# A change to a kernel

A Trainium2 kernel in raw Bass. Each change is traced through the code before it is run; then its result is given, and at the end why.

## The inputs

From the reference program:

~~~python
D_MODEL = 1024
BATCH = 1
SEQ = 256
DEPTH = 2
CHUNK = 64
N_META = 16
Q_BLOCK = 128
N_MIXERS = 2
MLA_HEADS = 16
MLA_Q_RANK = 384
MLA_KV_RANK = 256
MLA_NOPE = 64
MLA_ROPE = 32
MLA_V = 64
MLA_QK = MLA_NOPE + MLA_ROPE
ROPE_THETA = 10000.0
GLA_HEADS = 4
GLA_DK = D_MODEL // 2 // GLA_HEADS
GLA_DV = D_MODEL // GLA_HEADS
GLA_GATE_RANK = 16
GLA_TAU = 16.0
N_GROUPS = 4
EXPERTS_PER_GROUP = 8
N_EXPERTS = N_GROUPS * EXPERTS_PER_GROUP
TOP_K = 2
D_EXPERT = 256
EPS = 1e-6
N_MLA_LAYERS = (DEPTH + 1) // 2
N_GLA_LAYERS = DEPTH // 2
MLA_IN = MLA_Q_RANK + MLA_KV_RANK + MLA_ROPE
GLA_NK = GLA_HEADS * GLA_DK
GLA_NV = GLA_HEADS * GLA_DV
GLA_IN = 2 * GLA_NK + GLA_NV + GLA_GATE_RANK + GLA_NV
kernel_name = "hybrid_mla_gla_hmoe_streaming"
_drawn_inputs = setup_inputs
def setup_inputs(seed: int = 0) -> dict:
    key = jax.random.key(seed)
    ks = iter(jax.random.split(key, 40))
    f32 = jnp.float32
    def dense(shape, fan_in):
        return jax.random.normal(next(ks), shape, f32) * (fan_in ** -0.5)
    def gain(shape):
        return 1.0 + 0.01 * jax.random.normal(next(ks), shape, f32)
    def bias(shape, s):
        return s * jax.random.normal(next(ks), shape, f32)
    nm, ng = N_MLA_LAYERS, N_GLA_LAYERS
    return {
        "x": jax.random.normal(next(ks), (BATCH, SEQ, D_MODEL), f32),
        "meta_tokens": jax.random.normal(next(ks), (N_META, D_MODEL), f32),
        "norm_mix": gain((DEPTH, D_MODEL)),
        "norm_ffn": gain((DEPTH, D_MODEL)),
        "mla_w_in": dense((nm, D_MODEL, MLA_IN), D_MODEL),
        "mla_g_q": gain((nm, MLA_Q_RANK)),
        "mla_w_uq": dense((nm, MLA_Q_RANK, MLA_HEADS * MLA_QK), MLA_Q_RANK),
        "mla_g_kv": gain((nm, MLA_KV_RANK)),
        "mla_w_ukv": dense((nm, MLA_KV_RANK, MLA_HEADS * (MLA_NOPE + MLA_V)), MLA_KV_RANK),
        "mla_g_qn": gain((nm, MLA_QK)),
        "mla_g_kn": gain((nm, MLA_QK)),
        "mla_w_o": dense((nm, MLA_HEADS * MLA_V, D_MODEL), MLA_HEADS * MLA_V),
        "gla_w_in": dense((ng, D_MODEL, GLA_IN), D_MODEL),
        "gla_w_gate_up": dense((ng, GLA_GATE_RANK, GLA_NK), GLA_GATE_RANK),
        "gla_b_gate": bias((ng, GLA_NK), 0.1),
        "gla_g_out": gain((ng, GLA_DV)),
        "gla_w_o": dense((ng, GLA_NV, D_MODEL), GLA_NV),
        "moe_w_rg": dense((DEPTH, D_MODEL, N_GROUPS), D_MODEL),
        "moe_b_rg": bias((DEPTH, N_GROUPS), 0.01),
        "moe_w_re": dense((DEPTH, D_MODEL, N_EXPERTS), D_MODEL),
        "moe_b_re": bias((DEPTH, N_EXPERTS), 0.01),
        "moe_w_gate": dense((DEPTH, N_EXPERTS, D_MODEL, D_EXPERT), D_MODEL),
        "moe_w_up": dense((DEPTH, N_EXPERTS, D_MODEL, D_EXPERT), D_MODEL),
        "moe_w_down": dense((DEPTH, N_EXPERTS, D_EXPERT, D_MODEL), D_EXPERT),
    }
def setup_inputs(seed=0):
    import zlib
    import numpy as np
    out = dict(_drawn_inputs(seed))
    spreads = {}
    factors = {'mla_g_q': 5.239,
     'mla_g_kn': 3.108,
     'gla_g_out': 81.321,
     'moe_b_re': 3.875,
     'moe_b_rg': 2.756}
    for name, (base, spread) in spreads.items():
        noise = np.random.default_rng([zlib.crc32(name.encode()), seed]).standard_normal(out[name].shape)
        drawn = base * np.exp(spread * noise) if base else spread * noise
        out[name] = __import__('jax').numpy.asarray(drawn.astype(out[name].dtype))
    for name, factor in factors.items():
        out[name] = (out[name] * factor).astype(out[name].dtype)
    return out
~~~

## The kernel

This version passes the check below. Parts that the changes do not touch are left out, as marked.

~~~python
from contextlib import ExitStack
import numpy as np
import concourse.bass as bass
from concourse import mybir
F32 = mybir.dt.float32
BF16 = mybir.dt.bfloat16
I32 = mybir.dt.int32
ALU = mybir.AluOpType
ACT = mybir.ActivationFunctionType
AX = mybir.AxisListType
P = 128
D = 1024
KD = D // P
SEQ, META = 256, 16
POS = META + SEQ
CHUNK = 64
COL = [META, META + P, 0]
WID = [P, P, META]
QUAD = 32
EPS = 1e-6
HEADS, NOPE, ROPE, VD = 16, 64, 32, 64
# ... lines 22 to 27 left out
GH, GDK, GDV, GRANK, TAU = 4, 128, 256, 16, 16.0
SUB = 32
NSUB = SEQ // SUB
NG, EPG, NE, FE = 4, 8, 32, 256
SLOTS = 32
GE = 4
GROUPS = NE // GE
OFF = 1000.0
COMBINE = [0, 1, 7, 3, 4, 2]
# ... lines 37 to 42 stand in the diff
    parts, at, w = [], {}, 0
    def put(name, a):
        nonlocal w
        full = np.zeros((P, a.shape[1]), np.float32)
# ... lines 47 to 59 left out
    put("quads", (pr % QUAD < META).astype(np.float32)[:, None])
# ... lines 61 to 63 left out
    pos = np.stack([COL[0] + pr, COL[1] + pr, np.minimum(pr % QUAD, META - 1)], 1).astype(np.float32)
# ... lines 65 to 68 left out
    put("causal", np.concatenate([(col[None, :] <= (COL[i] + pr)[:, None]) for i in (0, 1)], 1))
# ... lines 70 to 85 left out
def build(nc, a, out, ctx):
# ... lines 87 to 96 left out
    ident, before, ones = c("ident"), c("before"), c("ones")
# ... lines 98 to 112 left out
    SLOT = [mem[:, i * PART:(i + 1) * PART] for i in range(NSLOT)]
# ... lines 114 to 155 left out
    hid, hidT = take(2, P), take(2, P)
    GT = [take(POS), take(POS)]
# ... lines 158 to 160 left out
    ysb = hflat[:, KD * P:KD * P + D]
# ... lines 162 to 191 left out
    oT = hT
# ... lines 193 to 211 left out
    gr = take(2, D)
# ... lines 213 to 222 left out
    ps = ctx.enter_context(nc.psum_tensor("ps", [P, 8, 512], F32))
    names = """in_x0 in_x1 in_meta w_z0 w_z1 in_c in_moe in_rows w_q w_kv w_out w_gqk w_gv w_gr
        act_link dve_link pool_link zeroed consts
        rows_squared rows_rstd spread_ok rstd_ok xn_act xn_turned hT_ok
# ... lines 227 to 237 stand in the diff
     rows_squared, rows_rstd, spread_ok, rstd_ok, xn_act, xn_turned, hT_ok,
# ... lines 239 to 249 stand in the diff
            self.rows = sem(f"{tag}_rows")
            self.rows_in = sem(f"{tag}_rows_in")
            self.turn = sem(f"{tag}_turn")
            self.turned = sem(f"{tag}_turned")
            self.read = sem(f"{tag}_read")
# ... lines 255 to 258 left out
            self.ya, self.yd = sem(f"{tag}_ya"), sem(f"{tag}_yd")
            self.comb = sem(f"{tag}_comb")
            self.add = sem(f"{tag}_add")
            self.seen = sem(f"{tag}_seen") if looped else None
    FAST = GroupSems("fast", False)
# ... lines 264 to 268 left out
    def rep3(ap, n):
        return ap.unsqueeze(3).to_broadcast([*ap.shape, n])
    def over(ap, n):
        return ap.unsqueeze(1).to_broadcast([ap.shape[0], n, ap.shape[1]])
# ... lines 273 to 287 stand in the diff
    N_ROWS = 2 * MASK_ROWS
    wz = ring[:, 0:KD * (ZA + ZB)].rearrange("p (k n) -> p k n", k=KD)
    o_q = KD * (ZA + ZB)
    wq = ring[:, o_q:o_q + 3 * HEADS * QK].rearrange("p (k n) -> p k n", k=3)
# ... lines 292 to 298 left out
    wmo, wqk, wv, wrr, wgo = (SLOT[i].rearrange("p (k n) -> p k n", k=KD) for i in (2, 0, 1, 2, 0))
    HK = KD // 2
    PARTS = 3 * GROUPS
# ... lines 302 to 304 left out
    WHALF = [r.rearrange("p (e n) -> p e n", e=GE) for r in HALVES]
    DHALF = [r.rearrange("p (e k n) -> p e k n", e=GE, k=2) for r in HALVES]
# ... lines 307 to 311 left out
    def read_by(l, q):
        p, m = divmod(q, 2)
        g, t = divmod(p, 3)
        return 6 * (GROUPS * l + g) + 2 * t + m + 1
# ... lines 316 to 321 left out
        earlier = [(m, q) for m in range(l + 1) for q in range(PARTS) if (m < l or q <= p) and q % RING == p % RING]
# ... lines 323 to 343 left out
    JOBS = [("lr", 0, "dve", 5), ("q", 0, "dve", 7), ("s", 0, "act", 6)] + [("q", n, "dve", n - 1) for n in range(1, GH)]
# ... lines 345 to 360 left out
    def overflow(eng, l):
        eng.wait_ge(flag_ok, l + 1)
        return eng.value_load(flag[0:1, l:l + 1], min_val=0, max_val=1) != 0
    def settled(eng, l):
        eng.wait_ge(moe_done, l + 1)
    @block.sync
    def _(sp):
        sp.dma_start(cst[:, 0:P], a["const"][:, 0:P]).then_inc(in_x0, 16)
        sp.dma_start(h[0], a["x"][0, 0:P, :]).then_inc(in_x0, 16)
        sp.dma_start(h[1], a["x"][0, P:SEQ, :]).then_inc(in_x1, 16)
        for wz_, done in ((0, w_z0), (1, w_z1)):
            sp.dma_start(wz[:, HK * wz_:HK * (wz_ + 1), :],
                         a["mla_w_in"][0].rearrange("(p k) n -> p k n", k=KD)[:, HK * wz_:HK * (wz_ + 1), :]).then_inc(done, 16)
        sp.dma_start(cst[:, P:BW], a["const"][:, P:BW]).then_inc(in_c, 16)
        sp.dma_start(wq, a["mla_uq"].rearrange("p (k n) -> p k n", k=3)).then_inc(w_q, 16)
        sp.dma_start(wkv, a["mla_ukv"].rearrange("p (k n) -> p k n", k=2)).then_inc(w_kv, 16)
# ... lines 377 to 380 left out
        sp.dma_start(wmo, a["mla_o"].rearrange("p (k n) -> p k n", k=KD)).then_inc(w_out, 16)
        sp.dma_start(late[:, :], a["late"]).then_inc(in_moe, 16)
        sp.dma_start(wgu, a["gate_up"]).then_inc(in_moe, 16)
        sp.dma_start(causal, a["const"][:, BW:CW]).then_inc(in_moe, 16)
# ... lines 385 to 389 left out
        def load_half(l, q):
            p, m = divmod(q, 2)
            done = {2 * PARTS - 4: up_landed, 2 * PARTS - 2: half_landed}.get(q, landing(l, p)[0])
            sp.dma_start(HALVES[place(l, q)], source(l, p // 3, p % 3)[:, m * HALF:(m + 1) * HALF]).then_inc(done, 16)
        def load_part(l, p):
            first = place(l, 2 * p)
            sp.dma_start(mem[:, first * HALF:first * HALF + PART], source(l, p // 3, p % 3)).then_inc(landing(l, p)[0], 16)
        def experts(l, first):
            for halves, wait in first:
                sp.wait_ge(*wait)
                for q in halves:
                    if len(halves) > 1 and not split(l, q // 2):
                        if q % 2 == 0:
                            load_part(l, q // 2)
                    else:
                        load_half(l, q)
            done = sum(len(halves) for halves, _ in first)
            for p in range(done // 2, PARTS):
                if split(l, p):
                    for q in (2 * p, 2 * p + 1):
                        if q >= done:
                            sp.wait_ge(FAST.read, read_by(l, q - NHALF[l]))
                            load_half(l, q)
                else:
                    sp.wait_ge(FAST.read, read_by(l, 2 * p + 1 - NHALF[l]))
                    load_part(l, p)
            with sp.If(overflow(sp, l)):
                K = OVER[l]
                sp.wait_ge(FAST.read, read_by(l, 2 * PARTS - 1))
                with sp.Fori(0, ROUNDS) as r:
                    with sp.Fori(0, GROUPS) as g:
                        for t in range(3):
                            sp.dma_start(SLOT[t], source(l, g, t)).then_inc(over_landed[l][t], 16)
                        sp.wait_ge(K.read, 6 * GROUPS * r + 6 * g + 6)
                        sp.sem_inc(K.seen, 1)
# ... lines 425 to 444 stand in the diff
        pool.memset(h[2], 0.0).then_inc(zeroed, 1)
        pool.memset(vtm[:, 0, 0:2, :], 0.0).then_inc(zeroed, 1)
        pool.memset(eps_b, EPS).then_inc(consts, 1)
# ... lines 448 to 486 left out
        for hp in range(HEADS // 2):
            pool.wait_ge(r_ready, hp + 1)
            if hp >= 2:
                pool.wait_ge(pv_done, hp - 1)
            pool.tensor_copy(rib[hp % 2].rearrange("p i (m f) -> p i m f", m=2), rep3(ri[hp % 2], VD)).then_inc(r_spread, 1)
        pool.wait_ge(moe_done, 1)
# ... lines 493 to 497 left out
        for j in range(1, 4):
            ins = pool.tensor_copy(rstd[QUAD * j:QUAD * (j + 1), 2:3], rstd[0:QUAD, 2:3])
# ... lines 500 to 509 left out
        for t in range(2):
            pool.wait_ge(g_osq, t + 1)
            link(pool.tensor_scalar(gos[:, t], gos[:, t], EPS, None, ALU.add))
            pool.tensor_tensor(gor[:, t], gos[:, t], half_root[:, 0:1].to_broadcast([P, GH]), ALU.pow).then_inc(g_orstd, 1)
    @block.tensor
    def _(pe):
        def norm(n):
            for i in ORDER[n]:
                pe.wait_ge(*H_DONE[n][i])
                turn(i, h[i].rearrange("p (q k) -> p k q", k=KD))
        def turn(i, src):
            for k in range(KD):
                R = WID[i]
# ... lines 523 to 529 stand in the diff
                    ahead(i)
                for b in range(2):
                    for k in range(KD):
                        if (i, b, k) == (1, 0, 2):
                            for t in ORDER[n][:-1]:
                                pe.wait_ge(*H_DONE[n][t])
                                turn(t, h[t].rearrange("p (q k) -> p k q", k=KD))
                        if (i, b, k) == (1, 0, 6):
                            pe.wait_ge(hT_ok, NB[n] + NORM_TILES[n] - 1)
                            pe.wait_ge(in_moe, IN_MOE)
                            logits(l, 5, COL[2] if NT[l] == 3 else META, COL[1])
                        if (i, b, k) == (1, 1, 2):
                            pe.wait_ge(lg_copied, l + 1)
                            pe.wait_ge(*HALF_ADDED[l])
# ... lines 544 to 550 stand in the diff
            pe.wait_ge(*H_DONE[n][1])
            turn(1, h[1].rearrange("p (q k) -> p k q", k=KD))
            pe.wait_ge(*xn_ready(n, 0))
            pe.wait_ge(sel_ok, 3 * l + 2)
            gathered(early, range(FILL[l]), True)
            pe.wait_ge(hT_ok, NB[n] + NORM_TILES[n])
            logits_by_token(l, 1)
            gathered(early, range(FILL[l], KD), True)
            for _ in range(BUSY[l]):
                pe.transpose(ps[:, 4, 0:P], ident, ident)
        def logits_turned(tiles):
            for i in tiles:
                mm = pe.transpose(ps[0:WID[i], 6, (NG + NE) * i:(NG + NE) * (i + 1)],
                                  lgT[0:NG + NE, COL[i]:COL[i] + WID[i]], ident[0:NG + NE, 0:NG + NE])
            mm.then_inc(lg_turned, 1)
        def logits_by_token(l, i):
            for k in range(KD):
                mm = pe.matmul(ps[:, 6, (NG + NE) * i:(NG + NE) * (i + 1)], hT[:, k, COL[i]:COL[i] + P], wr[:, l, k, :],
                               start=k == 0, stop=k == KD - 1)
            mm.then_inc(lg_turned, 1)
        def ranks(tiles, bank, ahead=()):
            for n, i in enumerate(tiles):
                all_ = [*ahead, *tiles[:n], i]
                for j in all_:
                    mm = pe.matmul(ps[:, bank, NE * i:NE * (i + 1)], before01 if j == i else ones01, sel01[:, j, :],
# ... lines 576 to 589 left out
        def meta_product(bank, src, ks, w, width):
            for n, k in enumerate(ks):
                for j in range(4):
                    mm = pe.matmul(ps[QUAD * j:QUAD * (j + 1), bank, 0:width], src[:, k, 0:QUAD],
                                   w[:, n, j * width:(j + 1) * width], start=n == 0, stop=n == len(ks) - 1)
            return mm
        def mla():
            pe.wait_ge(hT_ok, 3)
            for half, done in ((0, w_z0), (1, w_z1)):
                pe.wait_ge(done, 16)
# ... lines 600 to 609 left out
            def sums():
                pe.wait_ge(z_sq, 5)
                pe.wait_ge(lat_ok, 1)
                for i in range(3):
                    cols = slice(COL[i], COL[i] + P) if i < 2 else slice(0, QUAD)
# ... lines 615 to 671 left out
            def scores(hd):
                if hd >= 3:
                    pe.wait_ge(p_exp, hd - 2)
                pe.matmul(ps[:, hd % 3, 0:COL[1]], qT[0:KM, hd, META:META + P], kT[0:KM, hd, 0:COL[1]],
                          start=True, stop=True)
                pe.matmul(ps[:, hd % 3, COL[1]:PR], qT[0:KM, hd, COL[1]:POS], kT[0:KM, hd, :],
                          start=True, stop=True).then_inc(s_done, 1)
            def weights(hd):
                hp, m = divmod(hd, 2)
                pe.wait_ge(p_exp, hd + 1)
                if hd >= 3:
                    pe.wait_ge(pt_act if m == 0 else pt_dve, (hd - 3) // 2 + 1)
# ... lines 684 to 693 left out
                mm.then_inc(p_turned, 1)
            def values(hp):
                b = 6 + hp % 2
                if hp >= 2:
                    pe.wait_ge(o_copied, hp - 1)
                if hp == 1:
                    pe.wait_ge(mq_exp, 2)
                pe.wait_ge(r_spread, hp + 1)
                for i in range(2):
                    pe.transpose(ps[:, b, SEQ + i * P:SEQ + (i + 1) * P], rib[hp % 2][:, i, :], ident)
                pe.wait_ge(pt_dve, hp + 1)
                pe.wait_ge(pt_act, hp + 1)
                pair = (2 * hp, 2 * hp + 1)
                dst = [ps[VD * m:VD * m + VD, b, 0:SEQ] for m in range(2)]
                w = pT[hp % 2]
                for m, hd in enumerate(pair):
                    pe.matmul(dst[m], vt[:, 0, hd, :], w[m][:, 0:2 * P], start=True, stop=False)
                for i in range(2):
                    for m, hd in enumerate(pair):
                        pe.matmul(dst[m][:, i * P:(i + 1) * P], vtm[:, i, hd, :], w[1][:, 3 * P:4 * P], start=False, stop=False)
                for m, hd in enumerate(pair):
                    mm = pe.matmul(dst[m][:, P:], vt[:, 1, hd, :], w[m][:, 2 * P:3 * P], start=False, stop=True)
                mm.then_inc(pv_done, 1)
            def meta_values():
                pe.wait_ge(mq_shifted, 3)
                for hd in range(HEADS):
                    j, q = divmod(hd, MH)
                    hp, m = divmod(hd, 2)
                    mm = pe.matmul(ps[VD * m:VD * m + VD, 7, 2 * P + META * hp:2 * P + META * (hp + 1)], vtm[:, q // 2, hd, :],
                                   mpT[:, QUAD * j:QUAD * j + META], start=True, stop=True)
                mm.then_inc(mq_scored, 1)
            for s in range(MH):
                for j in range(4):
                    hd = j * MH + s
                    mm = pe.matmul(ps[QUAD * j:QUAD * (j + 1), 7, s * META:(s + 1) * META], qT[0:KM, hd, 0:QUAD],
# ... lines 729 to 734 left out
            for hp in range(HEADS // 2):
                for hd in (2 * hp, 2 * hp + 1):
# ... lines 737 to 739 left out
                    if hp and hd % 2 == 0:
                        values(hp - 1)
                if hp == 0:
                    meta_values()
# ... lines 744 to 751 stand in the diff
        def moe(l, then=None):
            nt = NT[l]
            pe.wait_ge(sel_ok, 3 * l + 3)
            ranks([1], 7, ORDER[2 * l + 1][:-1])
            for j in range(nt):
                mm = pe.matmul(ps[:, 5, 0:NE], ones01, sel01[:, j, :], start=j == 0, stop=j == nt - 1)
            mm.then_inc(count_done, 1)
            pe.wait_ge(*xn_ready(2 * l + 1, 1))
            def gather(K, n):
                for k in range(KD):
                    for i in range(nt):
                        mm = pe.matmul(ps[:, k // 4, (k % 4) * P:(k % 4 + 1) * P], xn[:, i, k, :], Sg[:, i, :],
                                       start=i == 0, stop=i == nt - 1)
                    if k % 4 == 3:
                        mm.then_inc(K.rows, 1)
            def gates_turned(K):
                for i in range(nt):
                    R = WID[i]
                    mm = pe.transpose(ps[:, 4, COL[i]:COL[i] + R], Gg[0:R, i, :], ident[0:R, 0:R])
                mm.then_inc(K.turn, 1)
            def expand(K, n, m, halves, waits=(), first=0):
                for b, w in enumerate(halves):
# ... lines 774 to 779 left out
                    for c in range(HK):
                        k = HK * b + c
                        for j in range(GE):
# ... lines 783 to 785 left out
                    mm.then_inc(K.read, 1)
# ... lines 787 to 791 left out
            def contract(K, b, w):
                for k in range(2):
                    for j in range(GE):
# ... lines 795 to 800 stand in the diff
                for i in range(nt):
                    pe.matmul(ps[0:WID[i], banks[nt * b + i], :], back[:, COL[i]:COL[i] + WID[i]],
                              ysb[:, b * 512:(b + 1) * 512], start=True, stop=True).then_inc(K.comb, 1)
            def spilled(K, n, sent, added):
                pe.wait_ge(K.send, 2 * sent + (-1))
                pe.wait_ge(K.add, added)
# ... lines 807 to 815 left out
                for b in range(2):
                    contract(K, b, DHALF[4 + b])
                for b in range(2):
                    combine(K, n, b, COMBINE, GT[0])
            def part(p):
                pe.wait_ge(*landing(l, p))
                return [(DHALF if p % 3 == 2 else WHALF)[place(l, 2 * p + m)] for m in range(2)]
            n0 = GROUPS * l
            pe.wait_ge(FAST.add, ADD0[l] + 1)
            pe.wait_ge(FAST.send, 2 * n0 + 1)
            gathered([1], range(KD), False)
            expand(FAST, n0, 0, part(0))
            pe.wait_ge(FAST.send, 2 * n0 + 2)
# ... lines 829 to 832 left out
            def whole_group(g):
                n = n0 + g
                pe.wait_ge(FAST.add, ADD0[l] + 1 + 2 * nt * g)
# ... lines 836 to 841 left out
                w = part(3 * g + 2)
                contract(FAST, 0, w[0])
                contract(FAST, 1, w[1])
            def combined(g):
                for b in range(2):
                    combine(FAST, n0 + g, b, PIPED, GT[g % 2])
            def last_group():
                g, n = GROUPS - 1, n0 + GROUPS - 1
                expand(FAST, n, 0, part(3 * g))
                up = views(3 * g + 1)
                expand(FAST, n, 1, up[:1], ((up_landed, 16 * (l + 1)),))
                unread(6, 12)
                expand(FAST, n, 1, up, ((up_landed, 16 * (l + 1)), landing(l, 3 * g + 1)), 1)
                unread(6, 4)
                pe.wait_ge(FAST.add, ADD0[l] + 1 + 2 * nt * g)
                hidden_turned(FAST, n)
                unread(6, 2)
                pe.wait_ge(FAST.hid_c, n + 1)
                pe.wait_ge(half_landed, 16 * (l + 1))
# ... lines 861 to 868 stand in the diff
                whole_group(g)
                expand(FAST, n0 + g + 1, 0, part(3 * g + 3))
                combined(g)
                expand(FAST, n0 + g + 1, 1, part(3 * g + 4))
            def late_groups():
                for g in range(EAGER, GROUPS - 1):
                    whole_group(g)
                    pe.wait_ge(FAST.rows_in, 2 * (n0 + g + 1) + 2)
                    combined(g)
                    if g < GROUPS - 2:
                        expand(FAST, n0 + g + 1, 0, part(3 * g + 3))
                        expand(FAST, n0 + g + 1, 1, part(3 * g + 4))
                last_group()
            def rounds():
                with pe.Fori(0, ROUNDS) as r:
                    with pe.Fori(0, GROUPS) as g:
                        n = r * GROUPS + g
                        spilled(OVER[l], n, n + r + 1, 2 * nt * n + r + 1)
# ... lines 887 to 896 left out
        def gla():
            pe.wait_ge(hT_ok, NB[3])
            def job(j):
                kind, n, _, bank = JOBS[j]
# ... lines 901 to 957 left out
            for g in range(GH):
# ... lines 959 to 966 left out
                mm.then_inc(g_attT, 1)
            pe.wait_ge(g_aT_act, 2)
            for t in range(2):
                for g in range(GH):
                    if t == 0:
                        pe.wait_ge(g_aT_dve, g + 1)
                        if g % 2 == 0:
                            pe.wait_ge(*emptied[V_END + 2 + g // 2])
                    elif g == 0:
                        pe.wait_ge(g_aT_dve, GH)
                    dst = ps[:, OBANK[t][g // 2], (g % 2) * GDV:(g % 2 + 1) * GDV]
                    cols = slice(g * GDV, (g + 1) * GDV)
                    pe.matmul(dst, attM[:, g, t * P:(t + 1) * P], gv[:, 2, cols], start=True, stop=False)
                    mm = pe.matmul(dst, attT[g][:, t * P:(t + 1) * P], gv[:, 0, cols], start=False, stop=t == 0)
                    if t:
                        mm = pe.matmul(dst, attT[g][:, 2 * P:3 * P], gv[:, 1, cols], start=False, stop=True)
                mm.then_inc(g_o, 1)
            def outputs_turned(t):
                pe.wait_ge(g_y, t + 1)
                if t:
                    pe.wait_ge(g_yT_act, 1)
                    pe.wait_ge(g_yT_dve, 1)
                for k in range(KD):
                    mm = pe.transpose(ps[:, 2 + k // 4, (k % 4) * P:(k % 4 + 1) * P], gr[:, t, k * P:(k + 1) * P], ident)
                mm.then_inc(g_yT, 1)
                if not t:
# ... lines 993 to 999 stand in the diff
            moe(1)
        pe.wait_ge(zeroed, 2)
        for _ in range(START):
# ... lines 1003 to 1007 left out
    def _(act):
        link = Links(act, act_link)
        def square(n, i):
            act.wait_ge(*H_DONE[n][i])
            return act.activation(xflat[:, i * D:(i + 1) * D], h[i], ACT.Square, scale=D ** -0.5,
# ... lines 1013 to 1025 left out
        def mla():
# ... lines 1027 to 1042 left out
            def copies(i):
                H = HEADS if i < 2 else MH
                W = 512 if i < 2 else MH * QK
                for n, j in enumerate(ajobs("q", i)):
                    act.wait_ge(a_job, j + 1)
                    act.copy(flat(q_sb[i])[:, n * W:(n + 1) * W], ps[:, abank(j), 0:W]).then_inc(a_act, 1)
# ... lines 1049 to 1070 left out
            def turned(i):
# ... lines 1072 to 1089 left out
            def exps(hd):
                hp, m = divmod(hd, 2)
                act.wait_ge(s_shift, hd + 1)
                if hd >= 4:
                    act.wait_ge(p_turned, 2 * hp - 2)
                    act.wait_ge(r_ready, hp - 1)
# ... lines 1096 to 1099 left out
                ins.then_inc(p_exp, 1)
            def odd_weights(hp):
                hd = 2 * hp + 1
                act.wait_ge(p_turned, hd + 1)
                if hp >= 2:
                    act.wait_ge(pv_done, hp - 1)
                act.copy(pT[hp % 2][1], ps[:, 3 + hd % 3, :]).then_inc(pt_act, 1)
# ... lines 1107 to 1111 left out
            for hp in range(HEADS // 2):
                if hp:
                    odd_weights(hp - 1)
                if hp == 1:
                    act.wait_ge(mq_scored, 3)
                    act.copy(oT[:, :, 0:META], ps[:, 7, 2 * P:3 * P].rearrange("p (k t) -> p k t", k=KD)).then_inc(mq_exp, 1)
# ... lines 1118 to 1122 left out
        def moe(l):
            n = 2 * l + 1
            c0 = 0 if NT[l] == 3 else META
            for i in ORDER[n]:
                if i == 1:
                    act.wait_ge(lg_done, l + 1)
                    act.copy(lgT[0:NG + NE, c0:COL[1]], ps[0:NG + NE, 5, 0:COL[1] - c0]).then_inc(lg_copied, 1)
# ... lines 1130 to 1135 left out
            act.activation(E5[:, 0:NT[l], :], E5[:, 0:NT[l], :], ACT.Exp).then_inc(e_exp, 1)
            def gates_copied(K, n, back):
                act.wait_ge(K.turn, n + 1)
                act.copy(back[:, c0:POS], ps[:, 4, c0:POS]).then_inc(K.turned, 1)
            def gated(K, n):
                act.wait_ge(K.read, 6 * n + 4)
                act.activation(hid_q, ps[:, 2, 0:FE].rearrange("p (q k) -> p q k", k=2), ACT.Silu).then_inc(K.silu, 1)
            def hidden_copied(K, n):
                act.wait_ge(K.hid_t, n + 1)
                act.copy(flat(hidT), ps[:, 3, 0:2 * P]).then_inc(K.hid_c, 1)
            def half_out(K, n):
                act.wait_ge(K.read, 6 * n + 5)
                act.copy(ysb[:, 0:512], ps[:, 5, :]).then_inc(K.ya, 1)
            n0 = GROUPS * l
            gates_copied(FAST, n0, GT[0])
            over_ = overflow(act, l)
            for g in range(GROUPS):
                gated(FAST, n0 + g)
                hidden_copied(FAST, n0 + g)
                if g < GROUPS - 1:
                    if g:
# ... lines 1157 to 1162 stand in the diff
                        n = r * GROUPS + g
                        gates_copied(OVER[l], n, GT[0])
                        gated(OVER[l], n)
                        hidden_copied(OVER[l], n)
                        half_out(OVER[l], n)
                settled(act, l)
        def gla():
            def evac(j):
                kind, n, _, bank = JOBS[j]
                act.wait_ge(g_job, j + 1)
                b = ps[:, bank, :]
                if kind == "s":
                    ins = act.copy(spread, b[:, 0:POS])
# ... lines 1176 to 1178 left out
                elif n == 4:
                    for g in range(GH):
                        rows = slice(QUAD * g, QUAD * g + META)
# ... lines 1182 to 1200 left out
            for m in range(2):
                act.wait_ge(g_attT, 2 * m + 2)
                act.copy(attM[0:META, 2 * m:2 * m + 2, :],
                         ps[0:META, 4 + m, :].rearrange("p (g n) -> p g n", g=2)).then_inc(g_aT_act, 1)
            for t in range(2):
                act.wait_ge(g_o, t + 1)
# ... lines 1207 to 1211 left out
                ins.then_inc(g_osq, 1)
                act.wait_ge(g_osq, t + 1)
            for t in range(2):
                act.wait_ge(g_yT, t + 1)
# ... lines 1216 to 1219 left out
                ins.then_inc(g_yT_act, 1)
        act.dma_start(gn[:, :, :], a["gains"]).then_inc(in_x0, 16)
        act.wait_ge(zeroed, 1)
        act.dma_start(h[2][0:META, :], a["meta_tokens"]).then_inc(in_meta, 16)
# ... lines 1224 to 1231 left out
    def _(dve):
        link = Links(dve, dve_link)
        TT, TS, STT = dve.tensor_tensor, dve.tensor_scalar, dve.scalar_tensor_tensor
        def gained(n, i):
            dve.wait_ge(xn_turned, NB[n] + ORDER[n].index(i) + 1)
            cols = slice(COL[i], COL[i] + WID[i])
            if i < 2:
                for b in range(2):
                    ins = TT(hT[:, 4 * b:4 * b + 4, cols], ps[:, 2 * i + b, :].rearrange("p (k q) -> p k q", k=4),
                             rep(gn[:, n, 4 * b:4 * b + 4], P), ALU.mult)
            else:
# ... lines 1243 to 1249 stand in the diff
                    if (i, b) == (1, 0):
                        for t in ORDER[n][:-1]:
# ... lines 1252 to 1260 stand in the diff
            route_last(l)
        def norm():
            for i in range(3):
                gained(2, i)
            dve.wait_ge(rows_rstd, 1)
            for t in range(3):
                R = WID[t]
                ins = TS(diag[0:R, COL[t]:COL[t] + R], ident[0:R, 0:R], rstd[0:R, t:t + 1], None, ALU.mult)
            ins.then_inc(spread_ok, 1)
        def mla():
            dve.wait_ge(in_x0, 48)
            for i in ORDER[0]:
                gained(0, i)
            dve.wait_ge(in_x0, 48)
# ... lines 1275 to 1286 left out
            for j in range(1, 4):
                ins = dve.tensor_copy(sh[QUAD * j:QUAD * (j + 1), 2:3], sh[0:QUAD, 2:3])
# ... lines 1289 to 1377 left out
            def shift(hd):
                dve.wait_ge(s_done, hd + 1)
                if hd >= 2:
                    dve.wait_ge(p_exp, hd - 1)
                dve.tensor_reduce(mx[hd % 2][:, 0:1], ps[:, hd % 3, 0:COL[1]], AX.X, ALU.max)
                link(dve.tensor_reduce(mx[hd % 2][:, 1:2], ps[:, hd % 3, COL[1]:PR], AX.X, ALU.max))
                STT(nb[hd % 2], mx[hd % 2], -1.0, scl[:, 0:2, hd], ALU.mult, ALU.mult).then_inc(s_shift, 1)
            def sums_turned_over(hp):
                dve.wait_ge(p_exp, 2 * hp + 2)
                if hp >= 2:
                    dve.wait_ge(r_spread, hp - 1)
                dve.reciprocal(ri[hp % 2], rs[hp % 2]).then_inc(r_ready, 1)
            def even_weights(hp):
                hd = 2 * hp
                dve.wait_ge(p_turned, hd + 1)
                if hp >= 2:
                    dve.wait_ge(pv_done, hp - 1)
                dve.tensor_copy(pT[hp % 2][0], ps[:, 3 + hd % 3, 0:3 * P]).then_inc(pt_dve, 1)
            def heads_out(hp):
                dve.wait_ge(pv_done, hp + 1)
                dve.tensor_copy(rows_ri[hp % 2], ps[:, 6 + hp % 2, SEQ:2 * SEQ]).then_inc(r_kept, 1)
                dve.wait_ge(r_kept, hp + 1)
                TT(oT[:, hp, META:], ps[:, 6 + hp % 2, 0:SEQ], rows_ri[hp % 2], ALU.mult).then_inc(o_copied, 1)
# ... lines 1401 to 1408 left out
            for hp in range(HEADS // 2):
# ... lines 1410 to 1412 left out
                    shift(2 * hp + 3)
                even_weights(hp)
                sums_turned_over(hp)
# ... lines 1416 to 1426 stand in the diff
            first = c("first")
            dve.wait_ge(lg_turned, 2 * l + 1)
            W = NG + NE
            dve.wait_ge(rstd_ok, rstd_count(2 * l + 1, 0))
            for i in tiles:
                R = slice(0, WID[i])
                ins = STT(L[R, i, :], ps[R, 6, W * i:W * (i + 1)], rstd[R, i:i + 1], rb[R, l, :], ALU.mult, ALU.add)
            link(ins)
            def choose(x, best, out):
                n = x.shape[2]
                link(TT(out, x, rep(best, n), ALU.is_equal))
                link(TT(out, out, over(first[:, NE - n:], nt), ALU.mult))
# ... lines 1439 to 1495 left out
        def gate(l):
            V = slice(0, NT[l])
# ... lines 1498 to 1500 left out
        def moe(l):
            nt, norm_n = NT[l], 2 * l + 1
            ranked(l, slice(1, 2), 2, 7)
            def dispatch(K, e0, sends):
                sent(slice(0, nt), e0).then_inc(K.send, 1)
                weighted(K, e0, sends)
            def weighted(K, e0, sends):
                s4, g4_ = (t[:, 0:nt, :].rearrange("p t (e s) -> p t e s", e=GE) for t in (Sg, Gg))
                dve.wait_ge(K.send, 2 * sends + (-1))
                TT(g4_, s4, rep3(gates[:, 0:nt, e0], SLOTS), ALU.mult).then_inc(K.send, 1)
# ... lines 1511 to 1518 left out
            def half_out(K, n):
                dve.wait_ge(K.read, 6 * n + 6)
                dve.tensor_copy(ysb[:, 512:], ps[:, 6, :]).then_inc(K.yd, 1)
            def added(K, combined, banks, b):
                for i in range(nt):
# ... lines 1524 to 1529 stand in the diff
            rows_kept(FAST, n0)
            gate(l)
            weighted(FAST, slice(0, GE), n0 + 1)
            dve.wait_ge(count_done, l + 1)
            link(dve.tensor_reduce(most[0:1], ps[0:1, 5, 0:NE], AX.X, ALU.max))
            TS(flag[0:1, l:l + 1], most[0:1], float(SLOTS), None, ALU.is_gt).then_inc(flag_ok, 1)
            dve.wait_ge(FAST.turn, n0 + 1)
            dispatch(FAST, slice(GE, 2 * GE), n0 + 2)
            over_ = overflow(dve, l)
            for g in range(GROUPS):
                hidden(FAST, n0 + g)
                if g < GROUPS - 1:
# ... lines 1542 to 1553 stand in the diff
                with dve.Fori(0, ROUNDS) as r:
                    opened = r * (2 * nt * GROUPS + 1) + 1
                    TS(flat(rm), flat(rm), -float(SLOTS), None, ALU.add).then_inc(K.add, 1)
                    dve.wait_ge(K.add, opened)
                    dispatch(K, slice(0, GE), r * (GROUPS + 1) + 1)
                    with dve.Fori(0, GROUPS) as g:
                        n = r * GROUPS + g
                        rows_kept(K, n)
                        dve.wait_ge(K.turn, n + 1)
                        dispatch(K, bass.ds(GE * g + GE, GE), n + r + 2)
                        hidden(K, n)
                        half_out(K, n)
                        for b in range(2):
                            added(K, n * (2 * nt), COMBINE, b)
            dve.memset(marker[0:1, l:l + 1], 0.0).then_inc(moe_done, 1)
        def gla():
            def evac(j):
                kind, n, _, bank = JOBS[j]
                dve.wait_ge(g_job, j + 1)
                b = ps[:, bank, :]
# ... lines 1574 to 1614 left out
            for g in range(GH):
                dve.wait_ge(g_attT, g + 1)
                dve.tensor_copy(attT[g], ps[:, g, 0:3 * P]).then_inc(g_aT_dve, 1)
            def outputs_scaled(t):
                dve.wait_ge(g_orstd, t + 1)
# ... lines 1620 to 1623 left out
                ins.then_inc(g_y, 1)
            def turned_kept(t):
                dve.wait_ge(g_yT, t + 1)
                TT(gyT[:, 4:8, t * P:(t + 1) * P].rearrange("p (g j) q -> p g j q", j=2),
                   ps[:, 3, :].rearrange("p (g j q) -> p g j q", g=2, j=2),
                   gout[:, :].unsqueeze(1).unsqueeze(3).to_broadcast([P, 2, 2, P]), ALU.mult).then_inc(g_yT_dve, 1)
            outputs_scaled(0)
# ... lines 1631 to 1637 stand in the diff
        gla()
        moe(1)
NAMES = ["x", "meta_tokens", "mla_w_in"]
def laid_out(inputs):
# ... lines 1642 to 1650 left out
    def parts(w, k):
        w = w.reshape(2, GROUPS, GE, P, 2, k // 2 * w.shape[3])
        return w.transpose(0, 1, 3, 4, 2, 5).reshape(2, GROUPS, P, -1)
    def halves(w):
        w = w.reshape(2, GROUPS, GE, P, 2, 2, D // 2).transpose(0, 1, 3, 5, 2, 4, 6)
        return w.reshape(2, GROUPS, P, -1)
    out = {}
    out["experts"] = np.stack([parts(x["moe_w_gate"], KD), parts(x["moe_w_up"], KD), halves(x["moe_w_down"])], 2)
# ... lines 1659 to 1665 left out
    both = np.concatenate([x["mla_g_qn"][0], x["mla_g_kn"][0]])
# ... lines 1667 to 1692 left out
~~~

## The check

Each version is built for the chip and then run in the instruction-level simulator with its race detector on. The run must end, and the outputs must be finite and agree with the reference within bounds. A version can fail by a data race, a semaphore race, a deadlock, NaN or inf, wrong values, a read of memory that it has not written, or a refusal by the build. The simulator fills memory that was never written with NaN and refuses most reads of bytes that still belong to an earlier tile. The race detector takes semaphore waits and drains, with what follows from them, as order. Queue order serves between TensorE's matmuls and transposes, except in the row-tile case below; on another engine it does not order a compute instruction's write after an earlier compute instruction's read, whatever the distance. It also counts as data races, when nothing orders them, two engines on one PSUM bank and 32-partition quadrant, reads included; two matmuls from different row tiles of one tiling mode into one bank and quadrant; and two Pool instructions in which different Q7 cores both read or both write the same 16 partitions, the cores being counted from each operand's start partition. A wait on an engine's compute instruction covers its earlier compute instructions. Most reads of SBUF or PSUM bytes last written under another tensor's name are refused, padding included.

## Change 1, to the kernel above

~~~diff
--- before.py
+++ after.py
@@ -37,6 +37,8 @@
 PIPED = [1, 3, 0, 7, 5, 4]
 OUT = [[0, 1, 2, 3], [4, 5, 6, 7]]
 OBANK = [[6, 7], [0, 1]]
+RIGHT = [1, 3, 6]
+QC = D // 4
 ROUNDS = -(-POS // SLOTS) - 1
 LATE = 2 * (KD + 1) * (NG + NE) + KD * QUAD + GH + GDV // P
 def constants():
@@ -227,11 +229,11 @@
         h_squared z_done z_sq cT_ok lat_ok z_sums z_kr lat_pooled
         a_job a_act a_dve q_squared k_squared q_sums k_sums k_rstd q_ready k_ready q_roped k_roped
         mq_scored mq_shifted mq_exp
-        s_done s_shift p_exp r_ready r_spread r_kept p_turned pt_act pt_dve pv_done o_copied mo_done mo_add
+        s_done s_shift p_exp r_ready r_spread r_kept p_turned pt_act pt_dve pv_done o_copied out_done out_add
         g_job g_act g_dve g_abs g_log gq_dif gq_exp gq_ok gk_dif gk_exp gk_ok g_att g_attm
-        g_attT g_aT_act g_aT_dve g_o g_osq g_orstd g_y g_yT g_yT_act g_yT_dve go_done go_add
+        g_attT g_aT_act g_aT_dve g_o g_osq g_orstd g_y g_yT g_yT_act g_yT_dve
         lg_done lg_copied lg_turned e_dif e_exp sel_ok rank_done count_done
-        flag_ok moe_done stored half_landed up_landed"""
+        flag_ok moe_done stored half_landed up_landed left_done left_kept"""
     S = {n: sem(n) for n in names.split()}
     (in_x0, in_x1, in_meta, w_z0, w_z1, in_c, in_moe, in_rows, w_q, w_kv, w_out, w_gqk, w_gv, w_gr,
      act_link, dve_link, pool_link, zeroed, consts,
@@ -239,11 +241,11 @@
      h_squared, z_done, z_sq, cT_ok, lat_ok, z_sums, z_kr, lat_pooled,
      a_job, a_act, a_dve, q_squared, k_squared, q_sums, k_sums, k_rstd, q_ready, k_ready, q_roped, k_roped,
      mq_scored, mq_shifted, mq_exp,
-     s_done, s_shift, p_exp, r_ready, r_spread, r_kept, p_turned, pt_act, pt_dve, pv_done, o_copied, mo_done, mo_add,
+     s_done, s_shift, p_exp, r_ready, r_spread, r_kept, p_turned, pt_act, pt_dve, pv_done, o_copied, out_done, out_add,
      g_job, g_act, g_dve, g_abs, g_log, gq_dif, gq_exp, gq_ok, gk_dif, gk_exp, gk_ok, g_att, g_attm,
-     g_attT, g_aT_act, g_aT_dve, g_o, g_osq, g_orstd, g_y, g_yT, g_yT_act, g_yT_dve, go_done, go_add,
+     g_attT, g_aT_act, g_aT_dve, g_o, g_osq, g_orstd, g_y, g_yT, g_yT_act, g_yT_dve,
      lg_done, lg_copied, lg_turned, e_dif, e_exp, sel_ok, rank_done, count_done,
-     flag_ok, moe_done, stored, half_landed, up_landed) = S.values()
+     flag_ok, moe_done, stored, half_landed, up_landed, left_done, left_kept) = S.values()
     class GroupSems:
         def __init__(self, tag, looped):
             self.send = sem(f"{tag}_send")
@@ -273,15 +275,16 @@
     def flat(ap):
         return ap.rearrange("p a b -> p (a b)")
     NT = [3, 2]
-    COMB0 = [0, 2 * NT[0] * GROUPS]
-    ADD0 = [0, 2 * NT[0] * GROUPS + 1]
+    COMB0 = [0, (2 * GROUPS + 1) * NT[0]]
+    ADD0 = [0, (2 * GROUPS + 1) * NT[0] + 1]
+    LAST_ADD = [ADD0[l] + 1 + 2 * NT[l] * (GROUPS - 1) for l in range(2)]
     NORM_TILES = [3, 3, 3, 2]
     NB = [sum(NORM_TILES[:i]) for i in range(5)]
     ORDER = [[0, 1, 2], [2, 0, 1], [0, 1, 2], [0, 1]]
-    H_DONE = [{0: (in_x0, 48), 1: (in_x1, 16), 2: (in_meta, 16)}, {2: (mo_add, 4), 0: (mo_add, 6), 1: (mo_add, 8)},
-              {i: (FAST.add, ADD0[0] + 1 + 2 * NT[0] * (GROUPS - 1) + NT[0] + i + 1) for i in range(3)}, {0: (go_add, 2), 1: (go_add, 4)}]
+    H_DONE = [{0: (in_x0, 48), 1: (in_x1, 16), 2: (in_meta, 16)}, {2: (out_add, 4), 0: (out_add, 6), 1: (out_add, 8)},
+              {i: (FAST.add, LAST_ADD[0] + 2 * NT[0] + i + 1) for i in range(3)}, {0: (out_add, 10), 1: (out_add, 12)}]
     EARLY_TILES = [slice(0, 3, 2), slice(0, 1)]
-    HALF_ADDED = [(mo_add, 7), (go_add, 3)]
+    HALF_ADDED = [(out_add, 7), (out_add, 11)]
     FILL, BUSY = [3, 5], [24, 36]
     IN_MOE = 48
     START = 7
@@ -425,20 +428,19 @@
                 sp.wait_ge(moe_done, l + 1)
         sp.wait_ge(k_sums, 3)
         turned = (a_job, len(AJOBS))
-        experts(0, [((0, 1, 2, 3), turned), ((6, 7, 8, 9), (o_copied, HEADS // 2)), ((4, 5), (mo_done, 8))])
+        experts(0, [((0, 1, 2, 3), turned), ((6, 7, 8, 9), (o_copied, HEADS // 2)), ((4, 5), (out_done, 8))])
         for i, (slot, done) in enumerate(((0, w_gqk), (1, w_gv), (2, w_gr))):
             sp.wait_ge(FAST.read, read_by(0, 2 * (PARTS - 3 + i) + 1))
             sp.dma_start(SLOT[slot], a["gla_parts"][i]).then_inc(done, 16)
         sp.wait_ge(g_job, K_END)
         sp.dma_start(SLOT[0], a["gla_parts"][3]).then_inc(w_out, 16)
         experts(1, [((0, 1), (g_job, V_END)), ((4, 5), (g_att, 2)), ((2, 3), (g_job, R_END)),
-                    ((6, 7, 8), (g_yT, 2)), ((9, 10), (go_done, 4))])
-        for b in range(2):
+                    ((6, 7, 8), (g_yT, 2)), ((9, 10), (out_done, 12))])
+        for b, cols in enumerate((slice(0, 512), slice(512, 512 + QC), slice(512 + QC, D))):
             for i in range(2):
-                cols = slice(b * 512, (b + 1) * 512)
-                sp.wait_ge(FAST.add, ADD0[1] + 1 + 2 * NT[1] * (GROUPS - 1) + NT[1] * b + i + 1)
+                sp.wait_ge(FAST.add, LAST_ADD[1] + NT[1] * b + i + 1)
                 sp.dma_start(out[0, i * P:(i + 1) * P, cols], h[i][:, cols]).then_inc(stored, 16)
-        sp.wait_ge(stored, 64)
+        sp.wait_ge(stored, 96)
     @block.gpsimd
     def _(pool):
         link = Links(pool, pool_link)
@@ -523,7 +525,7 @@
                 dst = ps[:, 2 * i + k // 4, (k % 4) * P:(k % 4 + 1) * P] if i < 2 else ps[:, 4, k * R:(k + 1) * R]
                 mm = pe.transpose(dst, src[0:R, k, :], ident[0:R, 0:R])
             mm.then_inc(xn_turned, 1)
-        def mixer_out(l, w, done, ahead=None):
+        def mixer_out(l, w, ahead=None):
             n = 2 * l + 1
             for i in range(2):
                 if ahead:
@@ -544,7 +546,7 @@
                             logits_turned(ORDER[n][:-1])
                         mm = pe.matmul(ps[:, OUT[l][2 * i + b], :], hT[:, k, META + i * P:META + (i + 1) * P],
                                        w[:, k, b * 512:(b + 1) * 512], start=k == 0, stop=k == KD - 1)
-                    mm.then_inc(done, 1)
+                    mm.then_inc(out_done, 1)
             early = ORDER[n][:-1]
             pe.wait_ge(sel_ok, 3 * l + 1)
             ranks(early, 4)
@@ -744,8 +746,8 @@
             values(HEADS // 2 - 1)
             pe.wait_ge(w_out, 16)
             pe.wait_ge(o_copied, HEADS // 2)
-            meta_product(4, oT, range(KD), wmo, D // 4).then_inc(mo_done, 4)
-            mixer_out(0, wmo, mo_done)
+            meta_product(4, oT, range(KD), wmo, D // 4).then_inc(out_done, 4)
+            mixer_out(0, wmo)
         def unread(bank, n):
             for _ in range(n):
                 pe.transpose(ps[:, bank, 0:P], ident, ident)
@@ -795,6 +797,17 @@
                         mm = pe.matmul(ps[32 * j:32 * j + 32, 5 + b, :], hidT[:, k, 32 * j:32 * j + 32],
                                        w[:, j, k, :], start=k == 0, stop=k == 1)
                 mm.then_inc(K.read, 1)
+            def contract_quarter(w, c_, bank):
+                for k in range(2):
+                    for j in range(GE):
+                        mm = pe.matmul(ps[32 * j:32 * j + 32, bank, 0:QC], hidT[:, k, 32 * j:32 * j + 32],
+                                       w[:, j, k, c_ * QC:(c_ + 1) * QC], start=k == 0, stop=k == 1)
+                return mm
+            def combine_quarter(c_, banks, back):
+                lo = 512 + c_ * QC
+                for i in range(nt):
+                    pe.matmul(ps[0:WID[i], banks[i], 0:QC], back[:, COL[i]:COL[i] + WID[i]], ysb[:, lo:lo + QC],
+                              start=True, stop=True).then_inc(FAST.comb, 1)
             def combine(K, n, b, banks, back):
                 pe.wait_ge(K.turned, n + 1)
                 pe.wait_ge(K.ya if b == 0 else K.yd, n + 1)
@@ -861,8 +874,14 @@
                 contract(FAST, 0, DHALF[place(l, 2 * PARTS - 2)])
                 unread(6, 3)
                 combine(FAST, n, 0, PIPED, GT[g % 2])
-                contract(FAST, 1, part(PARTS - 1)[1])
-                combine(FAST, n, 1, PIPED, GT[g % 2])
+                w = part(PARTS - 1)[1]
+                contract_quarter(w, 0, 6).then_inc(left_done, 1)
+                contract_quarter(w, 1, 2).then_inc(FAST.read, 1)
+                pe.wait_ge(left_kept, l + 1)
+                combine_quarter(0, PIPED[nt:], GT[g % 2])
+                pe.wait_ge(FAST.yd, n + 1)
+                pe.wait_ge(FAST.add, LAST_ADD[l] + nt)
+                combine_quarter(1, RIGHT, GT[g % 2])
             pe.wait_ge(flag_ok, l + 1)
             spills = pe.value_load(flag[0:1, l:l + 1], min_val=0, max_val=1)
             for g in range(EAGER):
@@ -993,7 +1012,7 @@
                     pe.wait_ge(w_out, 32)
                 pe.wait_ge(g_yT_act, t + 1)
                 pe.wait_ge(g_yT_dve, t + 1)
-            mixer_out(1, wgo, go_done, outputs_turned)
+            mixer_out(1, wgo, outputs_turned)
         def second_layer():
             norm(2)
             gla()
@@ -1157,6 +1176,8 @@
                         act.wait_ge(FAST.comb, COMB0[l] + 2 * NT[l] * g)
                     gates_copied(FAST, n0 + g + 1, GT[(g + 1) % 2])
                 half_out(FAST, n0 + g)
+            act.wait_ge(left_done, l + 1)
+            act.copy(ysb[:, 512:512 + QC], ps[:, 6, 0:QC]).then_inc(left_kept, 1)
             with act.If(over_):
                 with act.Fori(0, ROUNDS) as r:
                     with act.Fori(0, GROUPS) as g:
@@ -1243,7 +1264,7 @@
                 ins = TT(hT[:, :, cols], ps[:, 4, 0:KD * META].rearrange("p (k q) -> p k q", k=KD),
                          rep(gn[:, n, :], META), ALU.mult)
             ins.then_inc(hT_ok, 1)
-        def mixer_added(l, done, done0, added):
+        def mixer_added(l, done0):
             n = 2 * l + 1
             for i in range(2):
                 for b in range(2):
@@ -1252,9 +1273,9 @@
                             gained(n, t)
                     if (i, b) == (1, 1):
                         route(l, EARLY_TILES[l])
-                    dve.wait_ge(done, done0 + 2 * i + b + 1)
+                    dve.wait_ge(out_done, done0 + 2 * i + b + 1)
                     hh = h[i][:, b * 512:(b + 1) * 512]
-                    TT(hh, hh, ps[:, OUT[l][2 * i + b], :], ALU.add).then_inc(added, 1)
+                    TT(hh, hh, ps[:, OUT[l][2 * i + b], :], ALU.add).then_inc(out_add, 1)
             ranked(l, EARLY_TILES[l], 1, 4)
             sent(EARLY_TILES[l], slice(0, GE)).then_inc(sel_ok, 1)
             gained(n, 1)
@@ -1416,11 +1437,11 @@
                 if hp:
                     heads_out(hp - 1)
             heads_out(HEADS // 2 - 1)
-            dve.wait_ge(mo_done, 4)
+            dve.wait_ge(out_done, 4)
             for j in range(4):
                 hh = h[2][0:META, j * 256:(j + 1) * 256]
-                TT(hh, hh, ps[QUAD * j:QUAD * j + META, 4, 0:256], ALU.add).then_inc(mo_add, 1)
-            mixer_added(0, mo_done, 4, mo_add)
+                TT(hh, hh, ps[QUAD * j:QUAD * j + META, 4, 0:256], ALU.add).then_inc(out_add, 1)
+            mixer_added(0, 4)
         def route(l, V):
             tiles = range(3)[V]
             nt = len(tiles)
@@ -1524,6 +1545,15 @@
                     dve.wait_ge(K.comb, combined + (nt * b + i + 1))
                     hh = h[i][0:WID[i], b * 512:(b + 1) * 512]
                     TT(hh, hh, ps[0:WID[i], banks[nt * b + i], :], ALU.add).then_inc(K.add, 1)
+            def right_half(n):
+                dve.wait_ge(FAST.read, 6 * n + 6)
+                dve.tensor_copy(ysb[:, 512 + QC:], ps[:, 2, 0:QC]).then_inc(FAST.yd, 1)
+                for c_, banks in ((0, PIPED[nt:]), (1, RIGHT)):
+                    lo = 512 + c_ * QC
+                    for i in range(nt):
+                        dve.wait_ge(FAST.comb, COMB0[l] + 2 * nt * (GROUPS - 1) + nt * (c_ + 1) + i + 1)
+                        hh = h[i][0:WID[i], lo:lo + QC]
+                        TT(hh, hh, ps[0:WID[i], banks[i], 0:QC], ALU.add).then_inc(FAST.add, 1)
             n0 = GROUPS * l
             sent(slice(1, 2), slice(0, GE)).then_inc(FAST.send, 1)
             gate_weights(l)
@@ -1542,12 +1572,13 @@
                     rows_kept(FAST, n0 + g + 1)
                 if g == GROUPS - 1:
                     added(FAST, COMB0[l] + 2 * nt * g, PIPED, 0)
+                    right_half(n0 + g)
+                    break
                 half_out(FAST, n0 + g)
                 if g < GROUPS - 2:
                     dve.wait_ge(FAST.turn, n0 + g + 2)
                     dispatch(FAST, slice(GE * (g + 2), GE * (g + 3)), n0 + g + 3)
-                if g < GROUPS - 1:
-                    added(FAST, COMB0[l] + 2 * nt * g, PIPED, 0)
+                added(FAST, COMB0[l] + 2 * nt * g, PIPED, 0)
                 added(FAST, COMB0[l] + 2 * nt * g, PIPED, 1)
             with dve.If(over_):
                 K = OVER[l]
@@ -1631,7 +1662,7 @@
             turned_kept(0)
             outputs_scaled(1)
             turned_kept(1)
-            mixer_added(1, go_done, 0, go_add)
+            mixer_added(1, 8)
         mla()
         moe(0)
         norm()
~~~

### Trace

1. The hunks, in order.
- Constants: `RIGHT = [1, 3, 6]` (PSUM banks) and `QC = 256`.
- Names and `S.values()`: `mo_done`/`go_done` become `out_done`, `mo_add`/`go_add` become `out_add`; `left_done` and `left_kept` are appended.
- Counts: `COMB0[1]`, `ADD0[1]`, new `LAST_ADD`, `H_DONE`, `HALF_ADDED`.
- SP: expert waits on `out_done`; stores in three column slices, `stored` 96.
- PE `mixer_out`: signature and increment; the `mla` and `gla` calls.
- PE: `contract_quarter`, `combine_quarter`; the end of `last_group`, using banks 6, 2, `PIPED[nt:]` and `RIGHT`.
- ACT: a copy of bank 6 into `ysb[:, 512:768]`.
- DVE: `mixer_added` signature; `right_half`; `break` in the group loop; the meta adds.

2. Names. Four semaphores go and four come. The string and the tuple change in the same places: `out_done out_add` after `o_copied`, the `go_` pair dropped after `g_yT_dve`, the two new names after `up_landed`. The unpacking lines up and the total is unchanged. `LAST_ADD` is defined before `H_DONE`.

3. `out_done`. `meta_product(...).then_inc(out_done, 4)` gives 4; `mixer_out(0, wmo)` gives 5 to 8; `mixer_out(1, wgo, outputs_turned)` gives 9 to 12. DVE waits `done0 + 2 * i + b + 1`: 5..8 with `done0` 4, 9..12 with 8. SP waits 8 and 12, the ends of the two mixers. Only PE increments it. Do the new positional arguments fit? `mixer_out(l, w, ahead=None)` receives `outputs_turned` third, and `mixer_added(0, 4)` fits `(l, done0)`.

4. `out_add`. Meta adds give 1..4, layer 0 gives 5..8, layer 1 gives 9..12. `H_DONE[1]` asks 4, 6, 8; `H_DONE[3]` asks 10, 12; `HALF_ADDED` asks 7 and 11, the third add of each layer. Only DVE increments it, so no second source can meet a wait.

5. `FAST.add` and `FAST.comb`. Layer 0, nt = 3: one opening add, groups 0..6 give 42, so `LAST_ADD[0]` = 43. The last group gives 3 left, 3 first-quarter and 3 second-quarter adds, ending at 52. `ADD0[1] = 17 * 3 + 1` = 52 agrees. Combines: 42 + 3 + 3 + 3 = 51 = `COMB0[1]`. `right_half` waits `42 + 3 * (c_ + 1) + i + 1`: 46..48, then 49..51, the order PE issues them. Layer 1, nt = 2: `LAST_ADD[1]` = 52 + 1 + 28 = 81, last adds 82..87. The stores wait 82, 83; 84, 85; 86, 87. Six transfers of 16 make 96.

6. `FAST.read` and `FAST.yd`. In group 7 the four halves of the expands and `contract(FAST, 0, ...)` bring read to 6n+5; only `contract_quarter(w, 1, 2)` increments it again, to 6n+6. SP waits `read_by(0, 47)` = 48 before it refills the last weight half. Does 48 cover quarter 0, which increments another semaphore? It is an earlier PE instruction, and the Trainium skill's TensorE page says matmuls complete in program order. `yd` is incremented once by `right_half` in place of `half_out`, so n+1 keeps its meaning for the next layer.

7. Bank 6. `contract_quarter(w, 0, 6)` follows `unread(6, 3)`, on the same engine. The last foreign reader was DVE's `half_out` of group 6, before that group's adds, which PE covers with `pe.wait_ge(FAST.add, ADD0[l] + 1 + 2 * nt * g)`. ACT reads after `left_done`. PE's next write to bank 6 is `combine_quarter(1, RIGHT, ...)` with i = 2, after `pe.wait_ge(left_kept, l + 1)`. No pair is open.

8. Bank 2. `contract_quarter(w, 1, 2)` overwrites the bank ACT read in `gated`. Can that read still be running? `gated` precedes `hidden_copied` on ACT, which raises `hid_c`; `pe.wait_ge(FAST.hid_c, n + 1)` precedes both contracts. DVE's `hidden` body is left out, but `hidden_copied` copies the turned hidden rows and PE's `hidden_turned` consumes what `hidden` makes, so its PSUM reads lie before as well. DVE reads bank 2 only after read 6n+6, and without overflow rounds PE writes it next in `turn(1)` of `norm(2)`, after an add count past that copy.

9. First-quarter combine, issued before the `yd` wait that formerly covered earlier DVE work. Banks for nt = 3 are 7, 5, 4. Bank 5: ACT's `half_out` read ended before `ya`, on which `combine(FAST, n, 0, ...)` waited. Banks 7 and 4: group 6's adds of b = 1 are covered by the 43 wait in `last_group`. Bank 4's gate turn was copied out by ACT, and `pe.wait_ge(K.turned, n + 1)` covers that. For nt = 2 the banks are 0 and 7; bank 0's gathered rows were taken before `rows_in`, awaited in `late_groups`, and group 6's adds of b = 1, which read both banks, are covered by the same `FAST.add` wait in `last_group`, there 81. The left adds that may be running read 1, 3, 0 (nt = 3) or 1, 3 (nt = 2), disjoint from these.

10. Second-quarter combine. Banks 1, 3, 6 (or 1, 3). `pe.wait_ge(FAST.add, LAST_ADD[l] + nt)` is 46 or 83: all left adds have read 1 and 3. DVE meanwhile reads 7, 5, 4 or 0, 7. The banks are disjoint.

11. `ysb`. ACT writes 512:768 and DVE 768:1024. Is the previous `combine` of b = 1 still reading? Both writers wait on PE increments issued after group 6's combine. ACT overwriting DVE's group 6 bytes is ordered through `yd`, then PE, then `left_done`. Reads: quarter 0 after `left_kept`, quarter 1 after `yd`; the left half is as before. The later writers of the region come after adds, which follow combines, which follow `left_kept`.

12. `h`. The right-half adds read columns DVE wrote in group 6 on its own queue, whose order does not make that safe. DVE's `FAST.comb` waits are met by PE work issued after PE awaited `FAST.add` 43, which closes it by semaphore. The store of 512:768 overlaps only adds to 768:1024.

13. Shapes. `halves` lays each half out as e, k, 512, so `w[:, j, k, c_ * QC:(c_ + 1) * QC]` covers 0:256 and 256:512. Outputs of 32 partitions by 256 fp32 fit a bank; the four j write separate quadrants, so each `start` clears only its own bits, by the Trainium skill's PSUM page. `ysb` slices are 512:768 and 768:1024, matching `h`'s `lo`. ACT and DVE copies move fp32 from PSUM to SBUF, which is legal.

14. Progress. PE: contract 0, `ya` from ACT, combine 0, both quarters, then waits `left_kept`. ACT: `half_out`, `left_done`, copy. DVE: left adds on comb, then read 6n+6, copy, `yd`. PE then has `yd` and adds 46. Every wait is met by work issued earlier. The `break` falls in the last trip, and the DVE `If` follows it; overflow rounds use `OVER` semaphores and begin on `K.add`, raised after `right_half`.

15. Next layer's first writes. `turn(0)` writes banks 0, 1 after add 50 (bank 1's quarter read), `turn(1)` writes 2, 3 after 51 (bank 3's), `turn(2)` writes 4 after 52, which also frees bank 6. `H_DONE[2]` = 50 + i therefore frees exactly the needed banks and marks `h[i]` complete.

16. Weighing. No count, bank or buffer stands open in the printed lines. The riskiest new access is the first-quarter combine into banks 7, 5, 4 ahead of the `yd` wait; `pe.wait_ge(FAST.add, ADD0[l] + 1 + 2 * nt * g)` with the `ya` and `turned` waits closes it. Left-out lines (the `hidden` and `expand` bodies) carry the remaining doubt. The forecast is that the version should pass.

Verdict before the run: it passes the check (chance of passing: 90 in 100).

### Result

The version passed the check. It also gave the right result on a Trainium2 chip.

## Why change 1 passed

A near version failed with a data race:

~~~text
PsumBankConflict: PSUM bank conflict (core 0): DVE READ(ps) and the earlier PE WRITE(ps) both use PSUM bank 0, partitions 0-31, and nothing orders them: the earlier instruction is PE instruction #1569 and engine DVE is only synchronized with PE instructions through #1565.
Prior Instruction I-4953 :  PE Matmult out=[dt.float32@ps_set+384:[[4096, 128], [1, 128]]] in=[dt.float32@cst_set:[[788, 128], [1, 128]], dt.float32@rows_set+6147:[[8192, 128], [8, 128]]] start_tensor_calc=True stop_tensor_calc=True is_transpose=True tile_size=(128, 128) tile_position=(0, 0) 
[cut]
~~~

From that version to this one:

~~~diff
--- before.py
+++ after.py
@@ -38,5 +38,5 @@
 OUT = [[0, 1, 2, 3], [4, 5, 6, 7]]
 OBANK = [[6, 7], [0, 1]]
-RIGHT = [1, 3, 0]
+RIGHT = [1, 3, 6]
 QC = D // 4
 ROUNDS = -(-POS // SLOTS) - 1
~~~

The easiest break is the bank holding tile 2's second quarter in layer 0. After `combine_quarter(1, RIGHT, GT[g % 2])`, PE goes on to `norm(2)`. `H_DONE[2]` releases `turn(0)` at `FAST.add` 50, `turn(1)` at 51 and `turn(2)` at 52. Add 50 reads tile 0's bank 1, 51 reads tile 1's bank 3, and 52 reads tile 2's bank. `turn(0)` writes banks 0 and 1, so tile 2's bank, still unread at 50, must not be either.

`RIGHT = [1, 3, 6]` keeps it right. The printed norm turns write only banks 0 to 4, and `turn(2)`'s wait for 52 puts add 52 before all later PE work, bank 6's next use included.

The near version's `RIGHT = [1, 3, 0]` put that quarter in bank 0. Its message shows a PE transpose at `ps_set+384`, which is `turn(0)` with k = 3, against a DVE read of bank 0. The read is likely `right_half`'s tile 2 add: DVE is synchronized only through PE #1565, likely that tile's combine, four before #1569. Columns 384 on and 0:256 are disjoint, but the deciding rule, in the message and the Trainium skill's PSUM page, goes by bank and quadrant. Layer 1 has two tiles and never uses `RIGHT[2]`. The near version on a chip: not run.

The trace in hindsight. The forecast was right. Step 15 decided it: it matched the adds at 50, 51 and 52 with the banks of `turn`, exactly where the near version failed; step 16 nevertheless ranked the first-quarter combine as riskiest.

One step is false. Step 12 says the store of 512:768 "overlaps only adds to 768:1024". The store of `h[0]` is released at 84, so add 85, to `h[1]` columns 512:768, can also run beside it; the tile differs, so nothing conflicts.

Steps 8 and 9 leaned on left-out lines, the `hidden` body and the `rows_in` increments. The simulator's pass settles those doubts for its own check.

To carry over. When a last PSUM product is split and moved to other banks, list the banks the next phase writes after each tile's released count, and check that every tile not yet read lies outside them.
